# A change to a kernel

A Trainium2 kernel in raw Bass. Each change is traced through the code before it is run; then its result is given, and at the end why.

## The inputs

From the reference program:

~~~python
D_MODEL = 1024
BATCH = 1
SEQ = 512
DEPTH = 2
DEC_BATCH = 8
DEC_SEQ = 8
PAST_LEN = 256
PAGE_SIZE = 128
SSD_HEADS = 6
SSD_HEAD_DIM = 64
SSD_INNER = SSD_HEADS * SSD_HEAD_DIM
SSD_GROUPS = 2
SSD_STATE = 128
SSD_CONV = 4
SSD_CONV_DIM = SSD_INNER + 2 * SSD_GROUPS * SSD_STATE
SSD_CHUNK = 64
GLA_HEADS = 4
GLA_HEAD_K = 32
GLA_HEAD_V = 64
GLA_DK = GLA_HEADS * GLA_HEAD_K
GLA_DV = GLA_HEADS * GLA_HEAD_V
GLA_GATE_RANK = 16
GLA_TAU = 16.0
GLA_CHUNK = 16
ATT_HEADS = 6
ATT_HEAD_DIM = 64
ATT_DIM = ATT_HEADS * ATT_HEAD_DIM
DILATION_PATTERNS = ((128, 1), (512, 4), (2048, 16))
ATT_MAX_WINDOW = 2048
ATT_KEYS = DILATION_PATTERNS[0][0] // DILATION_PATTERNS[0][1] + 1
ATT_Q_BLOCK = 64
D_MIX = SSD_INNER + GLA_DV + ATT_DIM
IN_SPLITS = (SSD_INNER, SSD_CONV_DIM, SSD_HEADS,
             GLA_DK, GLA_DK, GLA_DV, GLA_DV, GLA_GATE_RANK,
             ATT_DIM, ATT_DIM, ATT_DIM)
D_IN_PROJ = sum(IN_SPLITS)
D_FF = ((8 * D_MODEL // 3 + 127) // 128) * 128
~~~

The reference program's inputs, by name, type and shape:

~~~text
x_prompt: float32 [1, 512, 1024]
x_sample: float32 [8, 8, 1024]
c_prompt: float32 [1, 1024]
c_sample: float32 [8, 1024]
state_ssd: float32 [2, 8, 6, 64, 128]
state_ssd_conv: float32 [2, 8, 3, 896]
state_gla: float32 [2, 8, 4, 32, 64]
cache_attn_k: float32 [2, 8, 256, 6, 64]
cache_attn_v: float32 [2, 8, 256, 6, 64]
w_in: float32 [2, 1024, 3222]
w_out: float32 [2, 1024, 1024]
ssd_conv_w: float32 [2, 4, 896]
ssd_conv_b: float32 [2, 896]
ssd_dt_bias: float32 [2, 6]
ssd_a_log: float32 [2, 6]
ssd_d: float32 [2, 6]
ssd_norm_w: float32 [2, 384]
gla_w_gate: float32 [2, 16, 128]
gla_b_gate: float32 [2, 128]
gla_norm_w: float32 [2, 64]
norm_w: float32 [2, 3, 1024]
w_mod: float32 [2, 1024, 9216]
b_mod: float32 [2, 9216]
ffn1_w_in: float32 [2, 1024, 5632]
ffn1_w_out: float32 [2, 2816, 1024]
ffn2_w_in: float32 [2, 1024, 5632]
ffn2_w_out: float32 [2, 2816, 1024]
norm_f: float32 [1024]
~~~

## The kernel

This version passes the check below. Parts that the changes do not touch are left out, as marked.

~~~python
import math
from contextlib import ExitStack
import concourse.bass as bass
from concourse import mybir
F32 = mybir.dt.float32
F32R = mybir.dt.float32r
I32 = mybir.dt.int32
ALU = mybir.AluOpType
ACT = mybir.ActivationFunctionType
AX = mybir.AxisListType
D = 1024
DEPTH = 2
SEQ = 512
NB, NI = 8, 8
TS = NB * NI
T = SEQ + TS
HALF = T // 2
P = 128
# ... lines 19 to 28 left out
GH, GK, GV = 4, 32, 64
GDV = GH * GV
# ... lines 31 to 35 left out
NCH = SEQ // P
NTT = NCH + 1
# ... lines 38 to 48 left out
IN_UNITS = [("gqk", O_GQ, 256), ("lr", O_LR, 128), ("gv", O_GV, 256),
# ... lines 50 to 52 left out
DT_AT = 32
# ... lines 54 to 88 left out
def program(nc, A, O):
    ctx = ExitStack()
    with ctx:
# ... lines 92 to 98 left out
        def sem(name):
            if name not in stage_sems:
                stage_sems[name] = stage_ctx.enter_context(nc.semaphore(name))
            return stage_sems[name]
# ... lines 103 to 130 left out
        PS = ctx.enter_context(nc.psum_tensor("PS", [P, 8, 512], F32))
        MASKS = (("levm", 8 * P), ("nwin", SEQ), ("ndec", PAST + TS), ("rmask", T), ("hmask", GDV), ("bd64", P), ("gts", P),
# ... lines 133 to 140 left out
        nwin, ndec, rmask, hmask, bd64, gts, tri = [mask(n) for n, _ in MASKS[1:]]
# ... lines 142 to 146 left out
        def carve(tensor, sizes, start=0):
            out, at = [], start
            for shape in sizes:
                v = tensor[:, at:at + size(shape)]
                if len(shape) == 2:
                    v = v.rearrange("p (a b) -> p a b", a=shape[0])
                elif len(shape) == 3:
                    v = v.rearrange("p (a b c) -> p a b c", a=shape[0], b=shape[1])
                out.append(v)
                at += size(shape)
            return out
# ... lines 158 to 163 left out
        def place(name, at, shape, dt=F32):
# ... lines 165 to 185 left out
        def bc(ap, axis, n):
            v = ap.unsqueeze(axis)
            shape = list(v.shape)
            shape[axis] = n
            return v.to_broadcast(shape)
# ... lines 191 to 217 left out
        def load_unit(e, n, i=0):
# ... lines 219 to 233 left out
            elif kind[0] == "in" and IN_UNITS[kind[1]][0] == "lr":
                for a, b, c0 in ((0, DT_AT, O_LR), (DT_AT, w, O_DT)):
                    e.dma_start(dst[:, :, a:b], dram_rows(A["w_in"], l)[:, :, c0:c0 + b - a]).then_inc(w_ready[n % 2], 16)
# ... lines 237 to 252 left out
        def split_hi(e, wH, n, i=0):
# ... lines 254 to 256 left out
            e.activation(slot_view(wH, n), slot_view(wslot, n), ACT.Copy).then_inc(w_hi, 1)
# ... lines 258 to 272 left out
        def out_hi(e, n):
# ... lines 274 to 276 left out
            e.activation(w[:], wslot[:, n % 2, :], ACT.Copy).then_inc(w_hi, 1)
# ... lines 278 to 331 left out
        def sum_squares(e, h, bank):
            e.matmul(PS[:, bank, 0:HALF], ones[:], half(rms, h), start=True, stop=False, skip_group_check=True)
            return e.matmul(PS[:, bank, 0:HALF], ones[:], half(sq[:, 1, :], h), start=False, stop=True,
                            skip_group_check=True)
# ... lines 336 to 339 left out
        def next_hi(e, unit):
            n, high, _ = unit
            e.wait_ge(w_ready[n % 2], 32 * (n // 2 + 1))
            e.activation(high, wslot[:, n % 2, 0:high.shape[-1]], ACT.Copy).then_inc(w_hi, 1)
# ... lines 344 to 351 left out
        with ExitStack() as st:
# ... lines 353 to 369 left out
            def _(e):
                for t in range(NCH):
                    e.dma_start(xin[:, t, :], A["x_prompt"][0, t * P:(t + 1) * P, :]).then_inc(s_in, 16)
                e.dma_start(xin[0:TS, NCH, :], A["x_sample"].rearrange("b i d -> (b i) d")).then_inc(s_in, 16)
# ... lines 374 to 412 left out
            def _(e):
                e.dma_start(cin[0:1, :], A["c_prompt"]).then_inc(s_cin, 16)
                e.dma_start(cin[1:NSEQ, :], A["c_sample"]).then_inc(s_cin, 16)
                e.dma_start(nfr[0:DT, :], A["norm_f"].rearrange("(a p) -> a p", p=P)).then_inc(s_cin, 16)
# ... lines 417 to 430 left out
                for d in range(DT):
                    e.wait_ge(s_tp, d + 1)
                    e.activation(xT[:, d, 0:SEQ], PS[:, 2 * (d % 2), :], ACT.Copy).then_inc(s_xp, 1)
                    e.activation(xT[:, d, SEQ:T], PS[:, 2 * (d % 2) + 1, 0:TS], ACT.Copy).then_inc(s_xs, 1)
# ... lines 435 to 446 left out
                for h in range(2):
                    e.activation(half(xsq[:, 0, :], h), PS[:, 2 + h, 0:HALF], ACT.Copy).then_inc(sem("part_sums_kept"), 1)
# ... lines 449 to 662 left out
        def tail_dve(e, q, m, banks, first_done, second_done, opening, before=lambda: None):
# ... lines 664 to 695 left out
        def ffn_block(l, q, k, m_gate, n0, next_units, pending):
# ... lines 697 to 699 left out
            if True:
# ... lines 701 to 766 left out
                def down_hi(e, n, i=0):
# ... lines 768 to 773 left out
                    e.activation(down_w(wqH, n), w_raw(n)[:, 0:HF * P], ACT.Copy).then_inc(w_hi, 1)
# ... lines 775 to 778 left out
                with nc.Block(no_gpsimd_drain=True) as block:
# ... lines 780 to 967 left out
                    def _(e):
                        def hi_gate(n, i, free):
                            raw_ready(e, n, i)
                            free()
                            e.activation(wqH[:, 0:2 * QW], w_raw(n)[:, 0:2 * QW], ACT.Copy).then_inc(hi, 1)
# ... lines 973 to 976 left out
                        def hi_sums():
                            e.activation(wqH[:, 2 * QW:4 * QW], sums, ACT.Copy).then_inc(hi, 1)
# ... lines 979 to 982 left out
                        def copy(g, m, dst, bank, done):
# ... lines 984 to 986 left out
                            e.activation(dst, PS[:, bank, 0:HALF], ACT.Copy).then_inc(snap, 1)
# ... lines 988 to 1037 left out
                        e.activation(wqH[:, 5 * QW:7 * QW], w_raw(n0 + 2)[:, 2 * QW:4 * QW], ACT.Copy).then_inc(w_hi, 1)
# ... lines 1039 to 1047 left out
                        def high_t(m):
                            e.wait_ge(sem(q + "t_ops"), (2, 3, 1, 4)[m])
                            e.activation(x_type(xH, XT2 + m), tb[:, m, :], ACT.Copy).then_inc(sem(q + "t_high"), 1)
# ... lines 1051 to 1351 left out
        for l in range(DEPTH):
# ... lines 1353 to 1357 left out
            (mix,) = carve(mix_t, [(DT, T)])
# ... lines 1359 to 1362 left out
            U_SIZES = [(CT, T + CONV - 1), (CT, NB, NI + CONV - 1), (CT, NTAIL)]
            U_t = own(ssd_in, "ssd_in", [P, sum(size(x) for x in U_SIZES)])
            U, Us, tail = carve(U_t, U_SIZES)
            xc = U[:, :, 0:T]
            (tiny,) = carve(small, [(14, 32)], 64)
# ... lines 1368 to 1376 left out
            glr, gv = scoped(gla_in2, "gla_in", [(1, T), (NTT, GDV)])
            gqT, gkT, glr = gqk[:, 0, :], gqk[:, 1, :], glr[:, 0, :]
            oT = gqk
# ... lines 1380 to 1392 left out
            Sn, Pr, PT = carve(att_t, [(2, SEQ), (2, SEQ), (2, NCH, P)])
            tmp_t = own(scope, q + "tmp", [P, 2 * T])
            (tmp,), ts = carve(tmp_t, [(2, T)]), Sn[:, 0, :]
# ... lines 1396 to 1408 left out
            def unit(u):
                return 2 * (u // (2 * NCH)) + u % 2, u // 2 % NCH
# ... lines 1411 to 1421 stand in the diff
            G, ga, gb, eG, qE, kE, wg = [v[:, 0, :] for v in (G, eG, kE, eG, qE, kE, wg)]
            LEVELS = [None, 0, 1, 6, 5, 4, 3, 2]
# ... lines 1424 to 1434 left out
            group_of = {k: min(n for n, g in enumerate(groups) if g[1] == k) for k in ("gqk", "lr", "gv", "aqk", "gr")}
            GATE_AT = group_of["gv"]
# ... lines 1437 to 1439 left out
            ATT_FROM = last_group[max(u for u, x in enumerate(IN_UNITS) if x[0] in ("aqk", "av"))] + 1
            CONV_ORDER = [g[4] - NJ for g in groups if g[1] == "zx" and g[4] >= NJ]
            CIN_AT = 6
            CIN_TURN = 3
            def conv_of(s):
# ... lines 1445 to 1451 stand in the diff
                n, part = divmod(s - DENSE_LAG, 2)
                return (ATT_FROM + n, part) if n >= 0 and ATT_FROM + n < NG else (None, 0)
            with nc.Block(no_gpsimd_drain=True) as block:
                @block.sync
                def _(e):
                    for dst, name in ((bias6, "ssd_dt_bias"), (alog6, "ssd_a_log"), (d6, "ssd_d")):
# ... lines 1458 to 1479 stand in the diff
                                for m in range(ATT_FROM - 2 * NTT + t, ATT_FROM, NTT):
                                    e.wait_ge(kept_by[m], kept_no[m])
                                if t < NCH:
                                    dst = O["v_p"][bass.ds(l, 1), 0, t * P:(t + 1) * P].rearrange("a t h d -> (a t) (h d)")
                                else:
                                    dst = O["v_s"][bass.ds(l, 1)].rearrange("a b i h d -> (a b i) (h d)")
                                e.dma_start(dst, av[0:P if t < NCH else TS, t, :]).then_inc(sem("v_stored"), 16)
                        load_unit(e, n)
                    e.wait_ge(sem("gla_stored"), 16 * 2 * GH)
                    e.wait_ge(sem("v_stored"), 16 * NTT)
# ... lines 1490 to 1496 stand in the diff
                    e.memset(dt_x, 0.0).then_inc(sem("dt_zero"), 1)
                    e.wait_ge(sem("gla_stored"), 16 * 2 * GH)
                    e.memset(U[:, :, 0:CONV - 1], 0.0).then_inc(sem("u_pads"), 1)
                @block.tensor
                def _(e):
                    def group(n, part=0, parts=1):
                        u, kind, form, c, m = groups[n]
                        b = bank_of(n)
                        if part == 0 and (n == 0 or groups[n - 1][0] != u):
                            e.wait_ge(w_split, u_in + u + 1)
                        if part == 0 and n >= 2:
                            e.wait_ge(kept_by[n - 2], kept_no[n - 2])
                        width = IN_UNITS[u][2]
                        w = [slot_view(x, u_in + u).rearrange("p (k n) -> p k n", k=DT) for x in (wH, wL)]
                        for kt in range(part * DT // parts, (part + 1) * DT // parts):
                            if form == "feature":
                                ins = products(e, [PS[:, b + h, 0:HALF] for h in range(2)],
                                               [x[:, kt, c * P:(c + 1) * P] for x in w],
                                               x_parts(hH, hL, kt), kt == 0, kt == DT - 1)
                            else:
                                at = kt * T + c * P
                                ins = products(e, [PS[:, b, 0:width]], [h[:, at:at + P] for h in (hH, hL)],
                                               [[x[:, kt, :] for x in w]], kt == 0, kt == DT - 1)
                        if part == parts - 1:
                            ins.then_inc(group_done, 1)
                    def gate_in():
# ... lines 1523 to 1529 left out
                        for c in range(NTT):
                            nt = P if c < NCH else TS
                            ins = e.matmul(PS[0:nt, 6, c * SH:(c + 1) * SH], glr[DT_AT:DT_AT + SH, c * P:c * P + nt],
                                           ident[DT_AT:DT_AT + SH, DT_AT:DT_AT + SH], start=True, stop=True,
                                           tile_position=(DT_AT, 0))
                        ins.then_inc(sem("dt_turned"), 1)
                    def level(n):
                        k_ = gkT if n == 0 else kx[:, n % 2, :]
                        q_ = gqT if n <= 1 else qx[:, n % 2, :]
# ... lines 1539 to 1544 left out
                        else:
                            e.wait_ge(sem("lev_qk"), LEV_QK[n])
                            e.wait_ge(sem("lev_kept"), GH * n)
                        for c in range(NCH):
                            for h in range(GH):
                                r = slice(h * GK, (h + 1) * GK)
                                ins = e.matmul(PS[:, 4 + h, c * HC:(c + 1) * HC], k_[r, c * P:(c + 1) * P],
                                               lev_columns(n, q_[r, c * P:(c + 1) * P]), start=True, stop=True,
                                               tile_position=(h * GK, 0))
                        if lev_width(n) == T:
                            for h in range(GH):
                                r = slice(h * GK, (h + 1) * GK)
                                ins = e.matmul(PS[0:TS, 4 + h, NCH * HC:NCH * HC + TS // 2], k_[r, SEQ:T],
                                               lev_columns(n, q_[r, SEQ:T]), start=True, stop=True,
                                               tile_position=(h * GK, 0))
                        ins.then_inc(sem("lev_scored"), 1)
                    def turn_ke():
                        e.wait_ge(sem("lev_kept"), GH * NLEV)
                        e.wait_ge(sem("kE_ready"), 2)
                        for c in range(NCH):
                            e.transpose(PS[:, 4, c * P:(c + 1) * P], kE[:, c * P:(c + 1) * P], ident[:])
                        e.transpose(PS[0:TS, 5, 0:P], kE[:, SEQ:T], ident[:]).then_inc(sem("kE_turned"), 1)
                    def intra(out, rows, tt, w, h):
                        return e.matmul(out, gv[rows, tt, h * GV:(h + 1) * GV], w, start=False, stop=True,
                                        skip_group_check=True)
# ... lines 1570 to 1601 stand in the diff
                        for p2 in range(2):
                            e.wait_ge(sem("o_squares"), p2 + 1)
                            e.wait_ge(sem("masks_loaded"), 16)
                            for h in range(2):
                                ins = e.matmul(PS[:, 4 + 2 * p2 + h, 0:HALF], bd64[:], halves(oroot[p2])[:, h, :],
                                               start=True, stop=True)
                            ins.then_inc(sem("o_sumsq"), 1)
                    def turn_cin():
                        e.wait_ge(sem("cin_loaded"), 16)
                        e.wait_ge(sem("gla_new"), 2)
                        for c in range(CT):
                            ins = e.transpose(PS[:, 7, c * NC3:(c + 1) * NC3], cin_rows[0:NC3, c * P:(c + 1) * P],
                                              ident[0:NC3, 0:NC3])
                        ins.then_inc(sem("cin_turned"), 1)
# ... lines 1616 to 1627 stand in the diff
                        if u >= 2:
                            e.wait_ge(sem("neg_scores"), u if u % 2 == 0 else u - 1)
# ... lines 1630 to 1671 left out
                    third_group(0)
                    first_groups(1)
# ... lines 1674 to 1684 stand in the diff
                        if 0 <= n - LEV_AT < NLEV:
                            level(n - LEV_AT)
# ... lines 1687 to 1689 left out
                            gla_chunk(n - STATE_AT - 1)
                        if n == STATE_AT + 1 + NCH:
# ... lines 1692 to 1697 stand in the diff
                            group(n, part, 2)
# ... lines 1699 to 1705 stand in the diff
                        if 0 <= s - 4 < NU and s % 2 == 0:
                            values(s - 4)
# ... lines 1708 to 1711 left out
                def keep(e, n, on_scalar):
# ... lines 1713 to 1715 left out
                    def move(dst, src, f=None, scale=1.0):
                        if on_scalar:
                            return e.activation(dst, src, ACT.Copy if f is None else f, scale=scale)
# ... lines 1719 to 1724 left out
                    elif kind == "gqk":
                        if m == 0:
                            ins = move(halves(gqT), bank2(b), scale=GK ** -0.5)
                        else:
                            ins = move(halves(gkT), bank2(b))
                    elif kind == "lr":
                        move(halves(glr[0:RANK, :]), PS[0:RANK, b:b + 2, 0:HALF])
                        ins = move(halves(glr[DT_AT:DT_AT + SH, :]), PS[DT_AT:DT_AT + SH, b:b + 2, 0:HALF])
                    elif kind == "gr":
                        ins = move(halves(grT[:, m, :]), bank2(b), ACT.Silu)
                    elif kind in ("av", "gv"):
                        width = IN_UNITS[u][2]
                        dst = av[0:nt, c, m * width:(m + 1) * width] if kind == "av" else gv[0:nt, c, :]
                        ins = move(dst, PS[0:nt, b, 0:width])
                    elif m < 3:
                        ins = move(halves(zT[:, m, :]), bank2(b), ACT.Silu)
                    else:
                        t = m - 3
                        e.wait_ge(sem("gla_stored"), 16 * 2 * GH)
                        move(U[:, t, CONV - 1:CONV - 1 + HALF], PS[:, b, 0:HALF])
                        move(U[:, t, CONV - 1 + HALF:CONV - 1 + SEQ], PS[:, b + 1, 0:SEQ - HALF])
                        ins = move(Us[:, t, :, CONV - 1:],
                                   PS[:, b + 1, SEQ - HALF:HALF].rearrange("p (b i) -> p b i", i=NI))
                    ins.then_inc(kept_by[n], 1)
                @block.scalar
                def _(e):
# ... lines 1751 to 1759 left out
                    e.activation(samples_of_h(hH), ts.rearrange("p (d t) -> p d t", d=DT), ACT.Copy)\
# ... lines 1761 to 1770 left out
                    def o_copy(u):
                        h, i = unit(u)
                        r = slice((h % 2) * AD, (h % 2 + 1) * AD)
                        e.wait_ge(sem("o_done"), u + 1)
                        e.activation(aqT[r, h // 2, i * P:(i + 1) * P], PS[r, 7, 0:P], ACT.Copy)\
                            .then_inc(sem("o_kept"), 1)
                    def lev_exp(n):
# ... lines 1778 to 1790 stand in the diff
                            e.wait_ge(sem("dt_kept"), 4)
                            e.activation(dt_abs, dt_abs, ACT.Exp, scale=-1.0).then_inc(sem("dt_exp"), 1)
# ... lines 1793 to 1798 left out
                        if n == GATE_AT + 2:
                            e.wait_ge(sem("g_sum"), 1)
                            e.activation(eG, G, ACT.Exp).then_inc(sem("eG_ready"), 1)
                            e.wait_ge(sem("g_end"), 2)
                            e.activation(kE, gb, ACT.Exp, scale=-1.0).then_inc(sem("kE_exp"), 1)
# ... lines 1804 to 1808 left out
                        if n == STATE_AT:
                            e.wait_ge(sem("kE_turned"), 1)
                            e.activation(kEt[:, 0:NCH, :], PS[:, 4, :].rearrange("p (c k) -> p c k", k=P), ACT.Copy)\
                                .then_inc(sem("kEt_kept"), 1)
                            e.activation(kEt[0:TS, NCH, :], PS[0:TS, 5, 0:P], ACT.Copy).then_inc(sem("kEt_kept"), 1)
# ... lines 1814 to 1820 stand in the diff
                                e.activation(oroot[p2], oT[:, p2, :], ACT.Square).then_inc(sem("o_squares"), 1)
                        if n == STATE_AT + 2 + NCH:
                            for p2 in range(2):
# ... lines 1824 to 1829 stand in the diff
                        n = group_of_tile[t]
                        e.wait_ge(kept_by[n], kept_no[n])
# ... lines 1832 to 1839 left out
                        e.activation(cv[:, i % 2, SEQ:T].rearrange("p (b i) -> p b i", i=NI), Us[:, t, :, 0:NI],
                                     ACT.Identity, scale=w0, bias=cb).then_inc(sem("conv_first"), 1)
                    for s in range(NS):
                        if 1 <= s <= NU:
# ... lines 1844 to 1850 stand in the diff
                            e.wait_ge(sem("conv_done"), CONV_ORDER.index(t) + 1)
                            e.activation(xc[:, t, :], xc[:, t, :], ACT.Silu)
# ... lines 1853 to 1856 left out
                def _(e):
                    link = Link(e, q + "norm_step")
                    s3 = ts.rearrange("p (d t) -> p d t", d=DT)
                    s4 = ts.rearrange("p (d b i) -> p d b i", d=DT, i=NI)
# ... lines 1861 to 1915 left out
                    def gates():
                        e.wait_ge(sem("gate_in"), 1)
                        e.tensor_scalar(halves(G), bank2(4), cols[:, R_BGATE:R_BGATE + 1], None, ALU.add)\
                            .then_inc(sem("gate_biased"), 1)
                        e.wait_ge(sem("gate_biased"), 1)
                        absolute(e, ga, G).then_inc(sem("gate_abs"), 1)
# ... lines 1922 to 1954 left out
                    def gla_norm(p2, h):
                        r, o = oroot[p2][:, h * HALF:(h + 1) * HALF], oT[:, p2, h * HALF:(h + 1) * HALF]
                        e.wait_ge(sem("o_root"), p2 + 1)
                        gla(e.reciprocal(r, r))
                        e.tensor_tensor(o, o, r, ALU.mult).then_inc(sem("o_scaled"), 1)
                    def taps(i):
# ... lines 1961 to 1966 left out
                        for k in range(1, CONV):
# ... lines 1968 to 1974 left out
                            ins = e.scalar_tensor_tensor(out=out, in0=Us[:, t, :, k:k + NI], scalar=w, in1=cs,
# ... lines 1976 to 1979 left out
                    def gate_sums():
# ... lines 1981 to 1983 left out
                        e.tensor_tensor_scan(G, rmask[:], gb, 0.0, ALU.mult, ALU.add).then_inc(sem("g_sum"), 1)
                        e.wait_ge(sem("g_sum"), 1)
                        for a, z, w in ((0, SEQ, P), (SEQ, T, NI)):
                            g3 = G[:, a:z].rearrange("p (c t) -> p c t", t=w)
# ... lines 1988 to 1990 left out
                    def distances(n):
                        k, w = LEVELS[n], lev_width(n)
                        x, g = X[:, n % 2, 0:w], G[:, 0:w]
# ... lines 1994 to 2004 left out
                    def scaled(n):
                        k, w = LEVELS[n], lev_width(n)
                        x, k_, q_ = X[:, n % 2, 0:w], kx[:, n % 2, 0:w], qx[:, n % 2, 0:w]
# ... lines 2008 to 2020 left out
                    def lev_keep(n, h):
# ... lines 2022 to 2027 left out
                        w4 = part(W[:, h, :].rearrange("p (c t) -> p c t", t=P))
                        p4 = scores_of(PS[:, 4 + h, 0:NCH * HC], NCH)
                        m4 = part(bc(levm[:, m, :], 1, NCH))
                        if lev_width(n) == T:
                            ws = part(bc(Ws[0:TS, h, :], 1, 1))
                            ps = scores_of(PS[0:TS, 4 + h, NCH * HC:NCH * HC + TS // 2], 1)
                            ms = part(bc(levm[0:TS, m, 0:TS], 1, 1))
# ... lines 2035 to 2037 left out
                        else:
                            e.wait_ge(sem("lev_kept"), GH * (n - 1) + h + 1)
                            if lev_width(n) == T:
                                e.copy_predicated(ws, ms.bitcast(I32), ps)
                            ins = e.copy_predicated(w4, m4.bitcast(I32), p4)
                        ins.then_inc(sem("lev_kept"), 1)
# ... lines 2044 to 2072 stand in the diff
                        if n == GATE_AT + 1:
                            gate_sums()
                        if n == GATE_AT + 2:
# ... lines 2076 to 2079 left out
                        if 0 <= v < NLEV:
# ... lines 2081 to 2085 left out
                            for h in range(GH):
                                lev_keep(v, h)
                            if v == 0:
                                e.wait_ge(sem("kE_exp"), 1)
                                e.tensor_tensor(kE, kE, gkT, ALU.mult).then_inc(sem("kE_ready"), 1)
                                e.wait_ge(sem("eG_ready"), 1)
                                e.tensor_tensor(qE, eG, gqT, ALU.mult).then_inc(sem("kE_ready"), 1)
                        if n == STATE_AT:
# ... lines 2094 to 2108 stand in the diff
                        n, part = group_at(s)
                        if s < NU and s % 2 == 0:
                            negate(s)
# ... lines 2112 to 2114 left out
                        if s == CIN_TURN:
                            e.wait_ge(sem("gla_stored"), 16 * 2 * GH)
                            e.wait_ge(sem("cin_turned"), 1)
# ... lines 2118 to 2125 stand in the diff
                            taps(conv_of(s))
            scope.close()
            gla_in2.close()
# ... lines 2129 to 2159 left out
            def tok(c):
                return (slice(c * P, (c + 1) * P), P) if c < NCH else (slice(SEQ, T), TS)
            with nc.Block(no_gpsimd_drain=True) as block:
                @block.sync
                def _(e):
                    def cache(name, b):
                        return A[name][bass.ds(l, 1), b].rearrange("a (s p) h d -> p (a s) (h d)", p=P)
# ... lines 2167 to 2169 left out
                    for t in range(NTT):
                        e.wait_ge(sem("ktok_kept"), t + 1)
                        if t < NCH:
                            dst = O["k_p"][bass.ds(l, 1), 0, t * P:(t + 1) * P].rearrange("a t h d -> (a t) (h d)")
                        else:
                            dst = O["k_s"][bass.ds(l, 1)].rearrange("a b i h d -> (a b i) (h d)")
                        e.dma_start(dst, key_rows(t)[0:P if t < NCH else TS]).then_inc(sem("k_stored"), 16)
                    e.wait_ge(sem("rows_kept"), 2)
                    e.dma_start(O["conv_p"][bass.ds(l, 1), 0].rearrange("a r n -> (a r) n"),
                                rows[0:CONV - 1, :]).then_inc(sem("rows_stored"), 16)
                    e.dma_start(O["conv_s"][bass.ds(l, 1)].rearrange("a b r n -> (a b r) n"),
# ... lines 2181 to 2185 left out
                    for b in range(NB):
                        e.dma_start(h0n[:, b], A["state_ssd"][bass.ds(l, 1), b]
# ... lines 2188 to 2208 left out
                def _(e):
# ... lines 2210 to 2240 left out
                    def outputs(p):
# ... lines 2242 to 2253 left out
                        for h in range(SH):
                            j, h2 = divmod(h, 2)
# ... lines 2256 to 2279 left out
                    def old_state_out(p, b):
                        e.wait_ge(sem("h0T_kept"), b + 1)
                        for h in range(SH):
                            j, h2 = divmod(h, 2)
                            at = j * TS + b * NI
                            ins = e.matmul(PS[h2 * 64:(h2 + 1) * 64, 6, at:at + NI], h0T[:, b % 2, h * SP_:(h + 1) * SP_],
                                           EC[:, p % 2, h, b * NI:(b + 1) * NI], start=False, stop=(b == NB - 1),
                                           skip_group_check=True)
                        ins.then_inc(sem("y_done") if b == NB - 1 else sem("h0_used"), 1)
                    def new_states(half):
# ... lines 2290 to 2296 left out
                        for h in range(SH):
                            j, h2 = divmod(h, 2)
                            g = h // R3
                            ins = e.matmul(PS[h2 * 64:(h2 + 1) * 64, NEW_BANKS[j], :], xdEs[r, h * SP_:(h + 1) * SP_],
                                           Btm[r, :, g * SN:(g + 1) * SN], start=True, stop=True,
                                           tile_position=(r.start, h2 * 64))
# ... lines 2303 to 2436 left out
                def _(e):
# ... lines 2438 to 2453 left out
                    def keep_keys(b):
# ... lines 2455 to 2460 left out
                        e.activation(KT[:, b % 2, 2, :], PS[:, 3, 0:PAST], ACT.Copy).then_inc(sem("ky_kept"), 1)
                    def keep_h0(b):
# ... lines 2463 to 2465 left out
                        e.activation(h0T[:, b % 2, :], PS[:, 2 + b % 2, 0:SI], ACT.Copy).then_inc(sem("h0T_kept"), 1)
# ... lines 2467 to 2476 left out
                    for k in range(NKB + 2):
                        p, g = divmod(k, 2)
                        exps(k)
                        if k == 0:
                            e.wait_ge(sem("rows_turned"), 1)
                            e.activation(rows[0:NTAIL, 0:512], PS[0:NTAIL, 2, :], ACT.Copy).then_inc(sem("rows_kept"), 1)
# ... lines 2483 to 2517 left out
                    for kt in READY[:2]:
                        e.activation(mix_tile(0, kt), mix[:, kt, :], ACT.Copy).then_inc(sem("mix_hi"), 1)
                    e.wait_ge(sem("dec_o_turned"), 1)
                    for h2 in range(2):
                        r = slice(h2 * AD, (h2 + 1) * AD)
                        e.activation(aqT[r, :, SEQ:T].rearrange("p j (b i) -> p j b i", i=NI),
                                     PS[r, 1, 0:SI].rearrange("p (j b i) -> p j b i", j=NJ, i=16)
                                     [:, :, :, h2 * NI:(h2 + 1) * NI], ACT.Copy).then_inc(sem("dec_o_kept"), 1)
                    e.wait_ge(sem("dec_o_kept"), 2)
                    for kt in READY[2:]:
                        e.activation(mix_tile(0, kt), mix[:, kt, :], ACT.Copy).then_inc(sem("mix_hi"), 1)
# ... lines 2529 to 2535 left out
                def _(e):
# ... lines 2537 to 2539 left out
                    def steps(p):
# ... lines 2541 to 2544 left out
                        e.tensor_tensor(Gm[:, p % 2, :].rearrange("p (h t) -> p h t", t=P)[0:n, :, 0:n],
                                        bc(tri[:] if c < NCH else tri8[:], 1, SH),
                                        bc(a_[0:n, c * SH:(c + 1) * SH], 2, n), ALU.mult).then_inc(sem("gm_ready"), 1)
                    def times_dt(p):
# ... lines 2549 to 2553 left out
                        e.tensor_tensor(heads(xdt[0:n, p % 2, :]), heads(PS[0:n, 7, 0:SI]),
                                        bc(dt_[0:n, c * SH:(c + 1) * SH], 2, SP_), ALU.mult).then_inc(sem("xdt_ready"), 1)
# ... lines 2556 to 2642 left out
                    e.tensor_copy(aexp[0:TS], bc(a_[0:TS, NCH * SH:NTT * SH], 2, SP_)).then_inc(sem("aexp_ready"), 1)
# ... lines 2644 to 2712 left out
            with nc.Block(no_gpsimd_drain=True) as block:
# ... lines 2714 to 2766 left out
                def _(e):
# ... lines 2768 to 2771 left out
                    for kt in ORDER[len(READY):]:
                        e.wait_ge(sem("y_normed"), 4)
                        e.activation(mix_tile(0, kt), mix[:, kt, :], ACT.Copy).then_inc(sem("mix_rest_hi"), 1)
# ... lines 2775 to 2817 left out
        with ExitStack() as st:
            hf, yt = scoped(st, "final", [(DT, T), (NTT, D)])
            with nc.Block() as block:
# ... lines 2821 to 2864 left out
                def _(e):
                    clear_retired(e)
                    for t in range(NTT):
                        e.wait_ge(sem("y_kept0"), t + 1)
                        e.wait_ge(sem("y_kept1"), t + 1)
                        if t < NCH:
                            e.dma_start(O["y_p"][0, t * P:(t + 1) * P, :], yt[:, t, :]).then_inc(sem("y_stored"), 16)
# ... lines 2872 to 2891 left out
    arrays, ins, outs = {}, {}, {}
# ... lines 2893 to 2895 left out
        ins[name] = nc.dram_tensor(f"in_{name}", a.shape, _mybir.dt.from_np(a.dtype), kind="ExternalInput").ap()
# ... lines 2897 to 2901 left out
~~~

## The check

Each version is built for the chip and then run in the instruction-level simulator with its race detector on. The run must end, and the outputs must be finite and agree with the reference within bounds. A version can fail by a data race, a semaphore race, a deadlock, NaN or inf, wrong values, a read of memory that it has not written, or a refusal by the build. The simulator fills memory that was never written with NaN and refuses most reads of bytes that still belong to an earlier tile. The race detector takes semaphore waits and drains, with what follows from them, as order. Queue order serves between TensorE's matmuls and transposes, except in the row-tile case below; on another engine it does not order a compute instruction's write after an earlier compute instruction's read, whatever the distance. It also counts as data races, when nothing orders them, two engines on one PSUM bank and 32-partition quadrant, reads included; two matmuls from different row tiles of one tiling mode into one bank and quadrant; and two Pool instructions in which different Q7 cores both read or both write the same 16 partitions, the cores being counted from each operand's start partition. A wait on an engine's compute instruction covers its earlier compute instructions. Most reads of SBUF or PSUM bytes last written under another tensor's name are refused, padding included.

## Change 1, to the kernel above

~~~diff
--- before.py
+++ after.py
@@ -1411,11 +1411,10 @@
             scale = AD ** -0.5
             nmax, rsum = small[:, 0:NU], small[:, NU:2 * NU]
             W, kEt, wg = carve(mix_t, [(GH, SEQ), (NTT, P), (1, P)])
-            G, eG, kE, S0, St, Ws = carve(U_t, [(1, T), (1, T), (1, T), (NB, GDV), (2, GDV), (GH, TS)])
+            G, eG, kE, S0, St, Ws = carve(U_t, [(1, T), (1, T), (1, T), (NB, GV), (2, GV), (GH, TS)])
             X, qx, qE = carve(att_t, [(2, T), (2, T), (1, T)])
             kx = tmp
             (kEm,) = carve(att_t, [(NB, P)])
-            masked = qx[:, 0, 0:GDV]
             cv = tmp
             oroot = [rms[:], tmp[:, 0, :]]
             cin_rows = gv.rearrange("p c v -> p (c v)")[:, 0:CT * P]
@@ -1445,7 +1444,7 @@
                 i, odd = divmod(s - CIN_AT - 2, 2)
                 return i if not odd and 0 <= i < CT else None
             SILU_AT = {19: CONV_ORDER[:3], 21: CONV_ORDER[3:6], 23: CONV_ORDER[6:]}
-            GLA_NORM_AT = {1: ((0, 0), (0, 1)), 4: ((1, 0),), 6: ((1, 1),)}
+            GLA_NORM_AT = {2: ((0, 1),), 4: ((1, 0),), 6: ((1, 1),)}
             DENSE_LAG = 2
             NS = NU + 3
             def group_at(s):
@@ -1458,22 +1457,21 @@
                         e.dma_start(dst, A[name][bass.ds(l, 1)].to_broadcast([P, SH])).then_inc(sem("ssd_params"), 16)
                     e.dma_start(wg[0:RANK, :], A["gla_w_gate"][l]).then_inc(sem("wg_loaded"), 16)
                     e.dma_start(masks[:], mask_rows).then_inc(sem("masks_loaded"), 16)
-                    e.wait_ge(sem("gla_zero"), 2)
                     for h in range(GH):
-                        e.dma_start(S0[h * GK:(h + 1) * GK, :, h * GV:(h + 1) * GV],
-                                    A["state_gla"][l, :, h].rearrange("b k v -> k b v")).then_inc(sem("s0_loaded"), 16)
+                        e.dma_start(S0[h * GK:(h + 1) * GK], A["state_gla"][l, :, h].rearrange("b k v -> k b v"))\
+                            .then_inc(sem("s0_loaded"), 16)
                     for n in range(u_in + 2, u_out + 2):
                         if n == u_in + 4:
                             clear_retired(e)
                         if n == u_in + 11:
-                            e.wait_ge(sem("gla_state"), 2 * NCH)
+                            e.wait_ge(sem("gla_state"), NCH)
                             for h in range(GH):
-                                e.dma_start(O["gla_p"][l, 0, h], St[h * GK:(h + 1) * GK, NCH % 2, h * GV:(h + 1) * GV])\
+                                e.dma_start(O["gla_p"][l, 0, h], St[h * GK:(h + 1) * GK, NCH % 2, :])\
                                     .then_inc(sem("gla_stored"), 16)
                             e.wait_ge(sem("gla_new"), 2)
                             for h in range(GH):
                                 e.dma_start(O["gla_s"][l, :, h].rearrange("b k v -> k b v"),
-                                            S0[h * GK:(h + 1) * GK, :, h * GV:(h + 1) * GV]).then_inc(sem("gla_stored"), 16)
+                                            S0[h * GK:(h + 1) * GK]).then_inc(sem("gla_stored"), 16)
                             e.dma_start(cin_rows[0:NC3, :], A["state_ssd_conv"][bass.ds(l, 1)]
                                         .rearrange("a b r n -> (a b r) n")).then_inc(sem("cin_loaded"), 16)
                             for t in range(NTT):
@@ -1490,7 +1488,6 @@
                     e.wait_ge(sem("masks_loaded"), 16)
                 @block.gpsimd
                 def _(e):
-                    e.memset(S0[:], 0.0).then_inc(sem("gla_zero"), 1)
                     e.memset(St[:, 0, :], 0.0).then_inc(sem("gla_zero"), 1)
                     for h in (hH, hL):
                         e.memset(h[:, DT * T:].bitcast(F32), 0.0).then_inc(sem("pads_ready"), 1)
@@ -1570,32 +1567,39 @@
                     def gla_chunk(c):
                         if c == 0:
                             e.wait_ge(sem("kEt_kept"), 2)
-                            e.wait_ge(sem("gla_zero"), 2)
+                            e.wait_ge(sem("gla_zero"), 1)
                         if c >= 2:
-                            e.wait_ge(sem("gla_masked"), c - 1)
-                        e.matmul(PS[:, 6 + c % 2, 0:GDV], kEt[:, c, :], gv[:, c, :], start=True, stop=True)\
-                            .then_inc(sem("gla_local"), 1)
+                            e.wait_ge(sem("gla_state"), c - 1)
+                        for h in range(GH):
+                            ins = e.matmul(PS[h * GK:(h + 1) * GK, 6 + c % 2, 0:GV], kEt[:, c, h * GK:(h + 1) * GK],
+                                           gv[:, c, h * GV:(h + 1) * GV], start=True, stop=True, tile_position=(0, h * GK))
+                        ins.then_inc(sem("gla_local"), 1)
                         if c >= 1:
-                            e.wait_ge(sem("gla_state"), 2 * c)
-                        for p2 in range(2):
-                            e.matmul(PS[:, 4 + p2, c * P:(c + 1) * P], St[:, c % 2, p2 * P:(p2 + 1) * P],
-                                     qE[:, c * P:(c + 1) * P], start=True, stop=False, skip_group_check=True)
-                            for h2 in range(2):
-                                h = 2 * p2 + h2
-                                ins = intra(PS[h2 * GV:(h2 + 1) * GV, 4 + p2, c * P:(c + 1) * P], slice(0, P), c,
-                                            W[:, h, c * P:(c + 1) * P], h)
+                            e.wait_ge(sem("gla_state"), c)
+                        for h in range(GH):
+                            p2, h2 = divmod(h, 2)
+                            r = slice(h * GK, (h + 1) * GK)
+                            e.matmul(PS[h2 * GV:(h2 + 1) * GV, 4 + p2, c * P:(c + 1) * P], St[r, c % 2, :],
+                                     qE[r, c * P:(c + 1) * P], start=True, stop=False, skip_group_check=True,
+                                     tile_position=(h * GK, h2 * GV))
+                        for h in range(GH):
+                            p2, h2 = divmod(h, 2)
+                            ins = intra(PS[h2 * GV:(h2 + 1) * GV, 4 + p2, c * P:(c + 1) * P], slice(0, P), c,
+                                        W[:, h, c * P:(c + 1) * P], h)
                         ins.then_inc(sem("gla_o"), 1)
                     def gla_sample_out():
                         e.wait_ge(sem("s0_loaded"), 16 * GH)
-                        e.wait_ge(sem("gla_masked"), NCH)
-                        for p2 in range(2):
-                            for b in range(NB):
-                                e.matmul(PS[:, 6, p2 * TS + b * NI:p2 * TS + (b + 1) * NI], S0[:, b, p2 * P:(p2 + 1) * P],
-                                         qE[:, SEQ + b * NI:SEQ + (b + 1) * NI], start=(p2 == 0 and b == 0), stop=False,
-                                         skip_group_check=True)
+                        e.wait_ge(sem("gla_state"), NCH)
+                        for b in range(NB):
+                            for h in range(GH):
+                                p2, h2 = divmod(h, 2)
+                                r = slice(h * GK, (h + 1) * GK)
+                                e.matmul(PS[h2 * GV:(h2 + 1) * GV, 6 + p2, b * NI:(b + 1) * NI], S0[r, b, :],
+                                         qE[r, SEQ + b * NI:SEQ + (b + 1) * NI], start=(b == 0), stop=False,
+                                         skip_group_check=True, tile_position=(h * GK, h2 * GV))
                         for h in range(GH):
                             p2, h2 = divmod(h, 2)
-                            ins = intra(PS[h2 * GV:(h2 + 1) * GV, 6, p2 * TS:(p2 + 1) * TS], slice(0, TS), NCH,
+                            ins = intra(PS[h2 * GV:(h2 + 1) * GV, 6 + p2, 0:TS], slice(0, TS), NCH,
                                         Ws[0:TS, h, :], h)
                         ins.then_inc(sem("gla_o"), 1)
                     def gla_norm_sums():
@@ -1616,12 +1620,13 @@
                     def gla_sample_state():
                         e.wait_ge(sem("kEm_ready"), 1)
                         e.wait_ge(sem("o_root"), 2)
-                        for n in range(NB // 2):
-                            for b in (n, n + NB // 2):
-                                r = slice(b // 4 * NB // 2 * NI, (b // 4 + 1) * NB // 2 * NI)
-                                ins = e.matmul(PS[:, 4 + b // 2, (b % 2) * GDV:(b % 2 + 1) * GDV], kEm[r, b, :],
-                                               gv[r, NCH, :], start=True, stop=True)
-                                ins.then_inc(sem("gla_new_local"), 1)
+                        for b in range(NB):
+                            r = slice(b // 4 * 32, (b // 4 + 1) * 32)
+                            for h in range(GH):
+                                ins = e.matmul(PS[h * GK:(h + 1) * GK, 6 + b // 4, b % 4 * GV:(b % 4 + 1) * GV], kEm[r, b, h * GK:(h + 1) * GK],
+                                               gv[r, NCH, h * GV:(h + 1) * GV], start=True, stop=True,
+                                               tile_position=(r.start, h * GK))
+                        ins.then_inc(sem("gla_new_local"), 1)
                     def scores(u):
                         h, i = unit(u)
                         r = slice((h % 2) * AD, (h % 2 + 1) * AD)
@@ -1674,11 +1679,7 @@
                     third_group(1).then_inc(group_done, 1)
                     e.wait_ge(sem("pads_ready"), 2)
                     for n in range(ATT_FROM):
-                        if n == ATT_FROM - 1:
-                            group(n, 0, 2)
-                            gla_sample_state()
-                            group(n, 1, 2)
-                        elif n >= 3:
+                        if n >= 3:
                             group(n)
                         if n == GATE_AT:
                             gate_in()
@@ -1692,6 +1693,8 @@
                             gla_sample_out()
                         if n == STATE_AT + 2 + NCH:
                             gla_norm_sums()
+                        if n == ATT_FROM - 1:
+                            gla_sample_state()
                     for s in range(NS):
                         n, part = group_at(s)
                         if n is not None:
@@ -1699,7 +1702,6 @@
                         if s == 0:
                             for m in range(ATT_FROM - 2, ATT_FROM):
                                 e.wait_ge(kept_by[m], kept_no[m])
-                            e.wait_ge(sem("gla_new"), 2)
                         if s < NU and s % 2 == 0:
                             scores(s)
                             scores(s + 1)
@@ -1778,13 +1780,14 @@
                         w = lev_width(n)
                         e.wait_ge(sem("lev_dist"), n)
                         e.activation(X[:, n % 2, 0:w], X[:, n % 2, 0:w], ACT.Exp).then_inc(sem("lev_exp"), 1)
-                    def after_group(n):
+                    def keep_group(n):
                         if on_act[n]:
                             keep(e, n, True)
+                    def split_ahead(n):
                         if n in last_group and groups[n][0] + 2 < NU_IN:
                             split_hi(e, wH, u_in + groups[n][0] + 2)
                     for n in range(ATT_FROM):
-                        after_group(n)
+                        keep_group(n)
                         if n == GATE_AT:
                             e.wait_ge(sem("gate_abs"), 1)
                             e.activation(ga, ga, ACT.Exp, scale=-1.0).then_inc(sem("gate_exp"), 1)
@@ -1814,7 +1817,7 @@
                         if n == STATE_AT + 1 + NCH:
                             e.wait_ge(sem("gla_o"), NCH + 1)
                             e.activation(oT[:, :, 0:SEQ], PS[:, 4:6, :], ACT.Copy).then_inc(sem("oT_kept"), 1)
-                            e.activation(oT[:, :, SEQ:T], PS[:, 6, 0:2 * TS].rearrange("p (a t) -> p a t", a=2), ACT.Copy)\
+                            e.activation(oT[:, :, SEQ:T], PS[:, 6:8, 0:TS], ACT.Copy)\
                                 .then_inc(sem("oT_kept"), 1)
                             e.wait_ge(sem("oT_kept"), 2)
                             for p2 in range(2):
@@ -1824,6 +1827,7 @@
                                 e.wait_ge(sem("o_sumsq"), p2 + 1)
                                 e.activation(halves(oroot[p2]), bank2(4 + 2 * p2), ACT.Sqrt, scale=1.0 / GV, bias=epsc[:])\
                                     .then_inc(sem("o_root"), 1)
+                        split_ahead(n)
                     def first_tap(i):
                         t = CONV_ORDER[i]
                         w0, cb = convw[:, t:t + 1], cols[:, R_CONVB + t:R_CONVB + t + 1]
@@ -1844,7 +1848,8 @@
                             exps(s - 1)
                         n, part = group_at(s)
                         if part:
-                            after_group(n)
+                            keep_group(n)
+                            split_ahead(n)
                         if conv_of(s) is not None:
                             first_tap(conv_of(s))
                         for t in SILU_AT.get(s, ()):
@@ -2044,29 +2049,19 @@
                     def gla_state(c):
                         e.wait_ge(sem("gla_local"), c + 1)
                         if c >= 1:
-                            e.wait_ge(sem("gla_state"), 2 * c)
-                        e.tensor_tensor(masked, PS[:, 6 + c % 2, 0:GDV], hmask[:], ALU.mult).then_inc(sem("gla_masked"), 1)
-                        if c >= 1:
                             e.wait_ge(sem("gla_o"), c)
-                        e.tensor_scalar(St[:, (c + 1) % 2, :], St[:, c % 2, :], eG[:, (c + 1) * P - 1:(c + 1) * P], None,
-                                        ALU.mult).then_inc(sem("gla_state"), 1)
-                        e.wait_ge(sem("gla_masked"), c + 1)
-                        e.wait_ge(sem("gla_state"), 2 * c + 1)
-                        e.tensor_tensor(St[:, (c + 1) % 2, :], St[:, (c + 1) % 2, :], masked, ALU.add)\
-                            .then_inc(sem("gla_state"), 1)
-                    def after_group(n):
+                            e.wait_ge(sem("gla_state"), c)
+                        e.scalar_tensor_tensor(out=St[:, (c + 1) % 2, :], in0=St[:, c % 2, :],
+                                               scalar=eG[:, (c + 1) * P - 1:(c + 1) * P], in1=PS[:, 6 + c % 2, 0:GV],
+                                               op0=ALU.mult, op1=ALU.add).then_inc(sem("gla_state"), 1)
+                    def keep_group(n):
                         if not on_act[n]:
                             keep(e, n, False)
+                    def split_ahead(n):
                         if n in last_group and groups[n][0] + 2 < NU_IN:
                             split_lo(e, wH, wL, u_in + groups[n][0] + 2)
                     for n in range(ATT_FROM):
-                        if n == ATT_FROM - 1:
-                            e.wait_ge(sem("gla_new"), 1)
-                            e.wait_ge(sem("gla_new_local"), NB)
-                            flat = S0.rearrange("p b v -> p (b v)")
-                            e.tensor_tensor(flat, PS[:, 4:8, :].rearrange("p b n -> p (b n)"), flat, ALU.add)\
-                                .then_inc(sem("gla_new"), 1)
-                        after_group(n)
+                        keep_group(n)
                         if n == GATE_AT:
                             gates()
                             dt_in()
@@ -2094,15 +2089,24 @@
                             e.wait_ge(sem("kEt_kept"), 2)
                             e.tensor_tensor(kEm[0:TS], bc(kEt[0:TS, NCH, :], 1, NB), bc(bsel[:], 2, P), ALU.mult)\
                                 .then_inc(sem("kEm_ready"), 1)
-                            e.wait_ge(sem("gla_zero"), 2)
+                            e.wait_ge(sem("gla_zero"), 1)
                         if 0 <= n - STATE_AT - 1 < NCH:
                             gla_state(n - STATE_AT - 1)
                         if n == STATE_AT + 2 + NCH:
                             dt_out()
                         if n == STATE_AT + 1 + NCH:
                             e.wait_ge(sem("gla_o"), NCH + 1)
-                            e.tensor_tensor(S0[:], S0[:], bc(eG[:, SEQ + NI - 1:T:NI], 2, GDV), ALU.mult)\
+                            e.tensor_tensor(S0[:], S0[:], bc(eG[:, SEQ + NI - 1:T:NI], 2, GV), ALU.mult)\
                                 .then_inc(sem("gla_new"), 1)
+                        if n == ATT_FROM - 1:
+                            gla_norm(0, 0)
+                            e.wait_ge(sem("gla_new"), 1)
+                            e.wait_ge(sem("gla_new_local"), 1)
+                            flat = S0.rearrange("p b v -> p (b v)")
+                            half = flat.rearrange("p (r n) -> p r n", r=2)
+                            e.tensor_tensor(half, PS[:, 6:8, 0:4 * GV], half, ALU.add).then_inc(sem("gla_new"), 1)
+                        else:
+                            split_ahead(n)
                     for s in range(NS):
                         if 1 <= s <= NU:
                             normalize(s - 1)
@@ -2118,8 +2122,11 @@
                             e.tensor_copy(Us[:, :, :, 0:CONV - 1],
                                           PS[:, 7, 0:CT * NC3].rearrange("p (c b r) -> p c b r", c=CT, b=NB))\
                                 .then_inc(sem("cin_kept"), 1)
+                        if s == 0:
+                            split_ahead(ATT_FROM - 1)
                         if part:
-                            after_group(n)
+                            keep_group(n)
+                            split_ahead(n)
                         for p2, h in GLA_NORM_AT.get(s, ()):
                             gla_norm(p2, h)
                         if conv_of(s) is not None:
~~~

### Trace

1. Diff in order.
- `U_t` carve: `S0` becomes (NB, GV), `St` (2, GV), and `Ws` moves down; `masked` goes.
- `GLA_NORM_AT`: (0,0) leaves s=1 and (0,1) moves to s=2.
- sync: no `gla_zero` wait, compact S0 loads, `gla_state` waited to NCH, compact stores.
- gpsimd: S0 memset removed.
- TensorE: `gla_chunk`, `gla_sample_out` (banks 6, 7) and `gla_sample_state` (banks 6, 7) use 32-row or 32-column tiles. The last goes after group ATT_FROM-1, and a `gla_new` wait at s=0 goes.
- ScalarE: `after_group` is split in two, and the sample copy reads `PS[:, 6:8, 0:TS]`.
- VectorE: fused state step, `gla_zero` 1, `gla_norm(0, 0)` and the new-state add at ATT_FROM-1, last `split_ahead` at s=0.

2. Carve. T=576, so G, eG and kE end at 1728, S0 (8*64) at 2240, St at 2368, Ws (4*64) at 2624. U is 7*579=4053 columns, so all of this lies inside U. Overwriters are `keep`, the U pad memset and, after them, the writes to `xc`, all behind `gla_stored` 128. Those stores follow `gla_state` 4 and `gla_new` 2, which follow `gla_o` 5. Ws, St, eG and G are finished by then. Closed.

3. Does anything still need the removed memset? Four DMAs write S0[h*32:(h+1)*32], all 8 samples and 64 values, so every partition is covered. The products read `S0[r, b, :]` after `s0_loaded` 64. VectorE scales S0 after `gla_o` 5, which carries that wait. `gla_zero` now has one increment, from `St[:, 0, :]`, and both waits ask for 1.

4. `gla_chunk`, c=0. Local product: K=128, M=32, N=64, head h to partitions 32h of bank 6 at (0, 32h). Four quadrants, one row tile. The state product takes rows 32h with K=32, M=64, N=128: heads 0 and 1 to bank 4 partitions 0 and 64, heads 2 and 3 to bank 5 likewise. Among these products each bank and quadrant sees one row tile in every trip. `start=True` clears the bits of its own two quadrants, as the Trainium skill's PSUM page states for `first_mm`, and then sets columns cP to cP+127. The `start=False` intra product adds there. c=3 clears bits of earlier columns but not their data, and those sums are complete.

5. State recurrence. At c=0 the step computes St[1] = St[0]*eG[:,127] + PS bank 6. At c=1 it waits `gla_local` 2, `gla_o` 1 and `gla_state` 1, then writes St[0], which chunk 0 had read. At c=3 it waits `gla_o` 3 and writes St[0], last read by chunk 2. TensorE chunk c waits `gla_state` c before reading St[c%2]. Bank reuse: c=2 waits `gla_state` 1, the reader of bank 6; c=3 waits 2. The instruction has one PSUM tensor input and an SBUF pointer scalar, which is legal. The final state is St[0], which sync stores as NCH % 2.

6. `gla_sample_out` waits `gla_state` 4, so VectorE is out of banks 6 and 7. For b=0 each head starts its own bank and quadrant pair. b=1..7 write fresh columns with cleared bits, which overwrites. Intra then adds over 64 set columns. Heads 2 and 3 sit on row tiles 64 and 96 in bank 7, and intra uses K=64 from row 0. Is that a clash of row tiles? The state products are 32-row tiles and intra a 64-row tile, so they are not row tiles of one tiling mode, which is what the check counts. Within the 32-row mode each bank and quadrant keeps one row tile. Some doubt remains about ordering across a mode change; the Trainium skill does not say more on that.

7. ScalarE copies [P,2,64] from banks 6 and 7 after `gla_o` 5. `gla_norm_sums` reuses banks 4 to 7 only after `o_squares`, which follows `oT_kept` 2. Shapes match.

8. `gla_sample_state` waits `kEm_ready` and `o_root` 2, so the square roots have left the banks. b=0..3 use rows 0..31 and bank 6, columns 0..255. b=4..7 use rows 32..63 and bank 7. Row tile 0 never meets row tile 32 in one bank. kEm is masked per sample, so other samples in the 32 rows add nothing. VectorE waits `gla_new_local` 1, on the last product; the tensor engine page has matmuls complete in order. `half` is [P,2,256] over S0, matching `PS[:, 6:8, 0:256]`: b=5 is bank 7 column 64, S0 column 320.

9. Does the removed `gla_new` wait expose anything at s=0? Banks 4 and 5 were freed by `o_root` 2. The line choosing the scores' banks is left out; `u >= 2` waiting on `neg_scores` implies two buffers, and `o_copy` and cin use bank 7. `turn_cin` keeps `gla_new` 2. Later attention work depends on VectorE's `negate` and `normalize`, which follow the add in its program. kEm shares 1024 columns with Sn, but `negate`, which writes Sn, follows VectorE's wait for `gla_new_local` 1, so it and the `exps` behind it are behind the products.

10. Deadlock. TensorE runs group ATT_FROM-1, then sample state, without needing the delayed split. VectorE keeps its group if it owns it, normalizes, then waits `gla_new_local`. Sync's wait at u_in+11 needs `gla_new` 2, which comes before VectorE's delayed split. At s=0 `negate(0)` needs `scores(0)`, which needs only keeps, done before either engine's split. The first dense group is at s=2: its weights come from the unit two back, and TensorE does nothing at s=0 or 1 that asks for the delayed one. For earlier n, the split comes after gate, level or state work that waits only on group n or earlier, while a split unit is first used at n+2 or later. No cycle.

11. Norm move. `gla_norm(0, 0)` waits `o_root` 1 and works on rms and oT half 0. (0,1), (1,0), (1,1) follow at 2, 4, 6, ahead of the first tap into tmp at s=8. Four `o_scaled` increments remain.

12. The name `half` is now local to the VectorE function, while an outer helper `half(...)` exists. Any call to it in that body before the assignment would fail the build. The printed lines of the body use only `halves`; lines 1861 to 1915 are left out and cannot be judged.

13. Weighing. No printed line gives a fault. The riskiest new access is the new-state add on banks 6 and 7 beside attention, closed by `gla_new_local` 1 and `o_root` 2. Next come the 32-row products under intra, closed by one row tile per bank and quadrant in each mode. The forecast is a pass, with leftover risk in the hidden use of `half` and in the mode mixing.

Verdict before the run: it passes the check (chance of passing: 76 in 100).

### Result

The version passed the check. It also gave the right result on a Trainium2 chip.

## Why change 1 passed

A near version failed with a data race:

~~~text
PsumBankConflict: PSUM bank conflict (core 0): PE WRITE(PS) and the earlier PE WRITE(PS) both use PSUM bank 6, partitions 0-31, and nothing orders them: the earlier instruction is PE instruction #4232 and engine PE is only synchronized with PE instructions through #4195. PSUM collision: two Tensor Engine matmuls from different row tiles (stationary operands at SBUF partitions 0 and 64, tiling mode 32x64) write the same PSUM bank quadrant (partitions 0-63 and 0-63) without ordering. The PE array runs different row tiles of one tiling mode concurrently; on trn2 this is NRT error 1004 (PSUM_COLLISION) at 4 or more fp32 columns per matmul and silently wrong sums at 1-2 columns.
[cut]
~~~

From that version to this one:

~~~diff
--- before.py
+++ after.py
@@ -1591,16 +1591,14 @@
                         e.wait_ge(sem("s0_loaded"), 16 * GH)
                         e.wait_ge(sem("gla_state"), NCH)
-                        for n in range(NB + 2):
+                        for b in range(NB):
                             for h in range(GH):
                                 p2, h2 = divmod(h, 2)
-                                b = n - 2 * p2
-                                if 0 <= b < NB:
-                                    r = slice(h * GK, (h + 1) * GK)
-                                    e.matmul(PS[h2 * GV:(h2 + 1) * GV, 6, p2 * TS + b * NI:p2 * TS + (b + 1) * NI],
-                                             S0[r, b, :], qE[r, SEQ + b * NI:SEQ + (b + 1) * NI], start=(p2 == 0 and b == 0),
-                                             stop=False, skip_group_check=True, tile_position=(h * GK, h2 * GV))
+                                r = slice(h * GK, (h + 1) * GK)
+                                e.matmul(PS[h2 * GV:(h2 + 1) * GV, 6 + p2, b * NI:(b + 1) * NI], S0[r, b, :],
+                                         qE[r, SEQ + b * NI:SEQ + (b + 1) * NI], start=(b == 0), stop=False,
+                                         skip_group_check=True, tile_position=(h * GK, h2 * GV))
                         for h in range(GH):
                             p2, h2 = divmod(h, 2)
-                            ins = intra(PS[h2 * GV:(h2 + 1) * GV, 6, p2 * TS:(p2 + 1) * TS], slice(0, TS), NCH,
+                            ins = intra(PS[h2 * GV:(h2 + 1) * GV, 6 + p2, 0:TS], slice(0, TS), NCH,
                                         Ws[0:TS, h, :], h)
                         ins.then_inc(sem("gla_o"), 1)
@@ -1626,5 +1624,5 @@
                             r = slice(b // 4 * 32, (b // 4 + 1) * 32)
                             for h in range(GH):
-                                ins = e.matmul(PS[h * GK:(h + 1) * GK, 7, b * GV:(b + 1) * GV], kEm[r, b, h * GK:(h + 1) * GK],
+                                ins = e.matmul(PS[h * GK:(h + 1) * GK, 6 + b // 4, b % 4 * GV:(b % 4 + 1) * GV], kEm[r, b, h * GK:(h + 1) * GK],
                                                gv[r, NCH, h * GV:(h + 1) * GV], start=True, stop=True,
                                                tile_position=(r.start, h * GK))
@@ -1820,5 +1818,5 @@
                             e.wait_ge(sem("gla_o"), NCH + 1)
                             e.activation(oT[:, :, 0:SEQ], PS[:, 4:6, :], ACT.Copy).then_inc(sem("oT_kept"), 1)
-                            e.activation(oT[:, :, SEQ:T], PS[:, 6, 0:2 * TS].rearrange("p (a t) -> p a t", a=2), ACT.Copy)\
+                            e.activation(oT[:, :, SEQ:T], PS[:, 6:8, 0:TS], ACT.Copy)\
                                 .then_inc(sem("oT_kept"), 1)
                             e.wait_ge(sem("oT_kept"), 2)
@@ -2106,5 +2104,6 @@
                             e.wait_ge(sem("gla_new_local"), 1)
                             flat = S0.rearrange("p b v -> p (b v)")
-                            e.tensor_tensor(flat, PS[:, 7, :], flat, ALU.add).then_inc(sem("gla_new"), 1)
+                            half = flat.rearrange("p (r n) -> p r n", r=2)
+                            e.tensor_tensor(half, PS[:, 6:8, 0:4 * GV], half, ALU.add).then_inc(sem("gla_new"), 1)
                         else:
                             split_ahead(n)
~~~

The easiest place to break was `gla_sample_out`, where full-height matmuls on a zero-padded `S0` became 32-row tiles, one per head. Heads 0 and 2 both write partitions 0-63, heads 1 and 3 partitions 64-127, with stationary operands starting at 0, 64 and 32, 96. The bank index `6 + p2` separates each pair: heads 0 and 1 use bank 6, heads 2 and 3 bank 7.

The near version put both pairs in bank 6, at columns `p2 * TS + b * NI`. Its message names bank 6, operands at partitions 0 and 64 and mode 32x64, which fits heads 0 and 2. Disjoint columns and the stagger `b = n - 2 * p2` order nothing. The deciding rule is in the message and the Trainium skill's PSUM page: different row tiles of one tiling mode must not write one bank and quadrant unordered.

`gla_sample_state` had the same shape of fault there: samples 0-3 (rows 0-31) and 4-7 (rows 32-63) all wrote bank 7. `6 + b // 4` separates them. That pair is not in the printed message, and its repair alone was not run. The kernel before the change used `4 + b // 2`, so rows 0-31 wrote banks 4 and 5, rows 32-63 banks 6 and 7. The ScalarE copy and the VectorE add were widened to `PS[:, 6:8, ...]` to match.

The trace in hindsight. The forecast was right. Steps 6 and 8 decided it: "Within the 32-row mode each bank and quadrant keeps one row tile", and row tile 0 never meets 32.

Step 2 is false in "`gla_state` 4 and `gla_new` 2, which follow `gla_o` 5". `gla_state` 4 needs only `gla_o` 3, and `gla_sample_out` waits for it before giving `gla_o` 5. Only `gla_new` follows `gla_o` 5, which is enough for the overlay.

Step 9 rested on left-out lines for the score banks and `exps`; step 10 partly on unseen split waits. The passes settle these as harmless here, with step 12's doubt over the local name `half` and step 6's over mixing 32-row and 64-row tiles.

To carry over. When full-height matmuls are split into row tiles, list for each matmul its row tile, PSUM bank and output quadrants, and check that no two row tiles of one tiling mode share a bank and quadrant unordered; disjoint columns or spacing in the issue order do not separate them.
